# A change to a kernel

A Trainium2 kernel in Tile for eight cores. Each change is traced through the code before it is run; then its result is given, and at the end why.

## The inputs

From the reference program:

~~~python
D_MODEL = 1024
BATCH = 1
SEQ = 512
DEPTH = 2
N_MIXERS = 2
N_MLSTM_LAYERS = (DEPTH + 1) // 2
N_CONV_LAYERS = DEPTH // 2
M_HEADS = 4
M_DV = D_MODEL // M_HEADS
M_DQK = M_DV // 2
M_QK_WIDTH = 2 * M_HEADS * M_DQK
M_V_WIDTH = M_HEADS * M_DV
M_IN_WIDTH = M_QK_WIDTH + M_V_WIDTH + M_V_WIDTH + 2 * M_HEADS
M_CONV_K = 4
M_CHUNK = 64
FGATE_BIAS = 3.0
C_KERNEL = 31
D_FF = 2816
F_CONV_K = 3
EPS = 1e-6
kernel_name = "hybrid_mlstm_conformer_convffn"
_first_inputs = setup_float32
_narrow_inputs = setup_float32
~~~

The reference program's inputs, by name, type and shape, before any split over the cores:

~~~text
x: bfloat16 [1, 512, 1024]
norm_mix: bfloat16 [2, 1024]
norm_ffn: bfloat16 [2, 1024]
norm_final: bfloat16 [1024]
m_w_in: bfloat16 [1, 1024, 3080]
m_conv_w: bfloat16 [1, 4, 1024]
m_conv_b: bfloat16 [1, 1024]
m_b_gates: bfloat16 [1, 8]
m_head_norm: bfloat16 [1, 1024]
m_w_out: bfloat16 [1, 1024, 1024]
c_w_in: bfloat16 [1, 1024, 2048]
c_b_in: bfloat16 [1, 2048]
c_dw_w: bfloat16 [1, 31, 1024]
c_dw_b: bfloat16 [1, 1024]
c_ln_g: bfloat16 [1, 1024]
c_ln_b: bfloat16 [1, 1024]
c_w_out: bfloat16 [1, 1024, 1024]
c_b_out: bfloat16 [1, 1024]
f_w_up: bfloat16 [2, 1024, 5632]
f_conv_w: bfloat16 [2, 3, 5632]
f_conv_b: bfloat16 [2, 5632]
f_w_down: bfloat16 [2, 2816, 1024]
~~~

## The kernel

This version passes the check below. Lines that stand in the diff are not repeated here, as marked.

~~~python
import math
from concourse import bass, mybir
BF = mybir.dt.bfloat16
F32 = mybir.dt.float32
A = mybir.AluOpType
ACT = mybir.ActivationFunctionType
AX = mybir.AxisListType
ALL = ("core_a", "core_b", "hbm")
EPS = 1e-6
D = 1024
KP = (118, 117, 117)
def input_shard_spec():
    return {
        "norm_ffn": (None, ALL),
        "norm_final": (ALL,),
        "m_head_norm": (None, ALL),
        "m_w_out": (None, None, ALL),
        "c_dw_w": (None, None, ALL),
        "c_dw_b": (None, ALL),
        "c_ln_g": (None, ALL),
        "c_ln_b": (None, ALL),
        "c_w_out": (None, None, ALL),
        "c_b_out": (None, ALL),
        "f_w_down": (None, None, ALL),
    }
def kernel(tc, ins, outs):
    nc = tc.nc
    v, s, g, pe = nc.vector, nc.scalar, nc.gpsimd, nc.tensor
    mm = pe.matmul
    with (
        tc.sbuf_pool(name="cp", bufs=1) as cp,
        tc.sbuf_pool(name="wk", bufs=2) as wk,
        tc.psum_pool(name="pm", bufs=4) as pm,
        tc.psum_pool(name="pb", bufs=2) as pb,
        tc.psum_pool(name="pc", bufs=2) as pc,
    ):
        pid = nc.sync.partition_id()
        pida = nc.scalar.partition_id()
        pidv = nc.vector.partition_id()
        def psum():
            return pm.tile([128, 512], F32, name="mm")
        def psum_b():
            return pb.tile([128, 512], F32, name="bc")
# ... lines 44 to 57 stand in the diff
        FR = [cp.tile([4, 2, 352], BF, name=f"FR{l}") for l in range(2)]
        FT = [cp.tile([118, 2, 3, 4], F32, name=f"FT{l}") for l in range(2)]
        PA = cp.tile([8, 128], BF, name="PA")
        PB = cp.tile([14, 128], BF, name="PB")
        PC = cp.tile([37, 128], BF, name="PC")
        pa = cp.tile([128, 8], F32, name="pa")
        pbt = cp.tile([128, 14], F32, name="pbt")
        pct = cp.tile([128, 37], F32, name="pct")
        bg = cp.tile([128, 8], BF, name="bg")
        gfin = cp.tile([128, 128], BF, name="gfin")
        identb = cp.tile([128, 128], BF, name="identb")
        identf = cp.tile([128, 128], F32, name="identf")
        triu = cp.tile([128, 128], F32, name="triu")
        onesf = cp.tile([128, 128], F32, name="onesf")
# ... lines 72 to 77 stand in the diff
                sem = next(semi)
                raw = src.dtype == BF and src.shape[-1] == 260
                inc = cc.remote_dma_broadcast_einops(
                    dst.bitcast(mybir.dt.int16) if raw else dst, src.bitcast(mybir.dt.int16) if raw else src, remote_sem=sem, repeat=pat)
                cc.wait_inc(sem, inc, acquire=[dst])
            mlp_cm = tc.sbuf_pool(name="ml", bufs=1)
            ml = mlp_cm.__enter__()
            x = ml.tile([128, 4, 1024], BF, name="x")
            wv = ml.tile([128, 8, 264], BF, name="wv")
# ... lines 87 to 123 stand in the diff
            nc.sync.dma_start(out=PC[33:34, :], in_=ins["c_dw_b"][:, :])
# ... lines 125 to 130 stand in the diff
            g.tensor_copy(identb[:], identf[:])
            g.memset(onesf[:], 1.0)
            g.memset(triu[:], 1.0)
            g.affine_select(out=triu[:], in_=triu[:], pattern=[[1, 128]], compare_op=A.is_ge, fill=0.0, base=0, channel_multiplier=-1)
            g.memset(maskb[:], 0.0)
# ... lines 136 to 146 stand in the diff
                v.tensor_copy(dst, p[0:dst.shape[0], 0:n])
# ... lines 148 to 168 stand in the diff
                            in1=pa[:, kk * 4:kk * 4 + 4, None].to_broadcast([128, 4, 128]),
                            op=A.mult,
                        )
# ... lines 172 to 184 stand in the diff
            v.tensor_copy(gf[:], GR[:, :, bass.ds(pidv // 2 + 4, 1)].rearrange("p a o -> p (a o)"))
            lf = ml.tile([128, 4], F32, name="lf")
            e1 = ml.tile([128, 4], F32, name="e1")
            s.activation(e1[:], gf[:], ACT.Abs)
            s.activation(e1[:], e1[:], ACT.Exp, scale=-1.0)
            s.activation(e1[:], e1[:], ACT.Ln, bias=1.0)
            v.scalar_tensor_tensor(out=lf[:], in0=gf[:], scalar=0.0, in1=e1[:], op0=A.min, op1=A.subtract)
            pB = psum_c()
            mm(pB[:, 0:4], lhsT=triu[:], rhs=lf[:], start=True, stop=False, skip_group_check=True)
            for b in range(3):
                mm(pB[:, b + 1:4], lhsT=onesf[:], rhs=lf[:, 0:3 - b], start=False, stop=b == 2, skip_group_check=True)
            Bc = ml.tile([128, 4], F32, name="Bc")
            Ac = ml.tile([128, 4], F32, name="Ac")
            Al = ml.tile([128, 4], F32, name="Al")
            v.tensor_copy(Bc[:], pB[:, 0:4])
            v.tensor_tensor(out=Ac[:], in0=gl[:], in1=Bc[:], op=A.subtract)
            v.tensor_scalar(out=Al[:], in0=Ac[:], scalar1=math.log(128 ** -0.5), scalar2=None, op0=A.add)
            pA = psum_b()
            for a in range(4):
                mm(pA[:, a * 128:(a + 1) * 128], lhsT=Ac[:, a:a + 1].to_broadcast([128, 128]), rhs=identf[:], start=True, stop=True)
            M = ml.tile([128, 512], F32, name="M")
            v.tensor_tensor_scan(out=M[:], data0=pA[:], data1=zer[:], initial=0.0, op0=A.max, op1=A.max)
            Mm = ml.tile([128, 4, 128], F32, name="Mm")
            v.tensor_tensor(out=Mm[:], in0=M[:].rearrange("p (a t) -> p a t", a=4), in1=maskb[:, None, :].to_broadcast([128, 4, 128]), op=A.add)
            E = ml.tile([128, 4, 512], BF, name="E")
            SE = ml.tile([128, 4, 512], BF, name="SE")
            def blocks(h):
                return [(a, max(0, a * 128 - h * 256)) for a in range(2 * h + 2)]
            for h in range(2):
                for a, lo in blocks(h):
                    t0 = h * 256 + lo
                    if t0 == a * 128:
                        s.activation(E[:, a, t0:t0 + 128], Mm[:, a, :], ACT.Exp, scale=-1.0, bias=Al[:, a:a + 1])
                        t0 += 128
                    if t0 < h * 256 + 256:
                        s.activation(E[:, a, t0:h * 256 + 256], M[:, t0:h * 256 + 256], ACT.Exp, scale=-1.0, bias=Al[:, a:a + 1])
            pM = psum_c()
            for a in range(4):
                mm(pM[:, a:a + 1], lhsT=M[0:1, a * 128:(a + 1) * 128], rhs=onesf[0:1, 0:1], start=True, stop=True)
            em = ml.tile([128, 4], F32, name="em")
            v.tensor_tensor(out=em[:], in0=pM[:, 0:4], in1=Bc[:], op=A.add)
            s.activation(em[:], em[:], ACT.Exp, scale=-2.0)
            tcols(pbt[:], PB[:], 14)
# ... lines 228 to 233 stand in the diff
                f = col.dtype == F32
# ... lines 235 to 240 stand in the diff
                for i in range(2):
                    p = psum()
# ... lines 243 to 252 stand in the diff
                        dst = ml.tile([128, 256], BF, name=f"q{h}")
                        v.scalar_tensor_tensor(out=dst[:], in0=th[:], scalar=1.0, in1=acc[:], op0=A.add, op1=A.mult)
                        qk.append(dst[:])
                    else:
                        v.scalar_tensor_tensor(out=kT[:, sl], in0=th[:], scalar=1.0, in1=acc[:], op0=A.add, op1=A.mult)
                po = psum()
# ... lines 259 to 265 stand in the diff
                    mm(p[:, lo:256], lhsT=kT[:, a * 128:(a + 1) * 128], rhs=q[:, lo:256], start=True, stop=True)
                    v.tensor_tensor(out=SE[:, a, h * 256 + lo:h * 256 + 256], in0=p[:, lo:256], in1=E[:, a, h * 256 + lo:h * 256 + 256], op=A.mult)
                nums = []
                bl = blocks(h)
                for o in range(2):
                    p = psum()
                    for n, (a, lo) in enumerate(bl):
                        mm(p[:, lo:256], lhsT=V[:, a, o * 128:(o + 1) * 128], rhs=SE[:, a, h * 256 + lo:h * 256 + 256], start=n == 0, stop=n == len(bl) - 1, skip_group_check=True)
                    nums.append(p)
                sq = []
                for o in range(2):
                    t = wk.tile([128, 256], BF, name=f"sq{o}")
                    s.activation(t[:], nums[o][:, 0:256], ACT.Square)
                    sq.append(t)
                pd = psum_c()
                for a2 in range(2):
                    a = 2 * h + a2
                    for b in range(a + 1):
                        mm(pd[:, a2:a2 + 1], lhsT=SE[:, b, a * 128:(a + 1) * 128], rhs=onesb[:], start=b == 0, stop=b == a)
                for a2 in range(2):
                    for o in range(2):
                        mm(pd[:, 2 + a2:3 + a2], lhsT=sq[o][:, a2 * 128:(a2 + 1) * 128], rhs=onesb[:], start=o == 0, stop=o == 1)
                dc = wk.tile([128, 4], F32, name="dc")
                v.tensor_copy(dc[:], pd[:, 0:4])
                mx = wk.tile([128, 2], F32, name="mx")
                v.tensor_tensor(out=mx[:], in0=dc[:, 0:2], in1=dc[:, 0:2], op=A.mult)
                v.tensor_tensor(out=mx[:], in0=mx[:], in1=em[:, 2 * h:2 * h + 2], op=A.max)
                v.scalar_tensor_tensor(out=mx[:], in0=mx[:], scalar=256 * EPS, in1=dc[:, 2:4], op0=A.mult, op1=A.add)
                rs = wk.tile([128, 2], BF, name="rs")
                g.tensor_tensor(out=rs[:], in0=mx[:], in1=ndh[:, 0:2], op=A.pow)
                G = wk.tile([128, 256], F32, name="G")
                v.scalar_tensor_tensor(out=G[:], in0=tho[:], scalar=1.0, in1=nums[0][:, 0:256], op0=A.add, op1=A.mult)
                pr = bcast2(rs)
                P = wk.tile([128, 256], BF, name="P")
                v.scalar_tensor_tensor(out=P[:], in0=G[:], scalar=hn8[:, 0:1], in1=pr[:, 0:256], op0=A.mult, op1=A.mult)
                allgather(agP[h][:], P[:])
            def send_x(i, h, gcol):
                sl = slice(h * 256, h * 256 + 256)
                xg = wk.tile([128, 260], BF, name="xg")
                sq = wk.tile([128, 256], BF, name="sqx")
                s.activation(sq[:], xr[:, sl], ACT.Square)
                s.activation(xg[:, 0:256], xr[:, sl], ACT.Copy, scale=gcol)
                p = psum_c()
# ... lines 309 to 329 stand in the diff
                for a2 in range(2):
                    a = 2 * h + a2
                    mm(p[:, a2 * 128:(a2 + 1) * 128], lhsT=xo[:, a, :], rhs=identb[:], start=a2 == 0, stop=False, skip_group_check=True)
                for k in range(8):
# ... lines 334 to 340 stand in the diff
                    for u in range(2):
                        p = psum()
                        for k in range(8):
                            mm(p[0:n, 0:258], lhsT=up[l][:, k, u, j::3], rhs=B[:, k, 0:258], start=k == 0, stop=k == 7)
                        w = FT[l]
                        acc = wk.tile([118, 256], F32 if u == 0 else BF, name=f"acc{u}")
                        s.activation(acc[0:n], p[0:n, 2:258], ACT.Identity, scale=w[0:n, u, j, 2:3], bias=w[0:n, u, j, 3:4])
                        for t in range(2):
                            v.scalar_tensor_tensor(out=acc[0:n], in0=p[0:n, t:t + 256], scalar=w[0:n, u, j, t:t + 1], in1=acc[0:n], op0=A.mult, op1=A.add)
                        res.append(acc)
                    th = wk.tile([118, 256], BF, name="thf")
                    s.activation(th[0:n], res[0][0:n], ACT.Tanh)
                    si = wk.tile([118, 256], BF, name="sif")
# ... lines 354 to 360 stand in the diff
                    for j in range(3):
                        c = (u * 3 + j) * 4
                        mm(pp[0:KP[j], c:c + 4], lhsT=FR[l][:, u, j::3], rhs=identb[0:4, 0:4], start=True, stop=True)
                v.tensor_scalar(out=FT[l][0:117, 0], in0=pp[0:117, 0:12].rearrange("p (j t) -> p j t", j=3), scalar1=0.5, scalar2=None, op0=A.mult)
                v.tensor_copy(FT[l][0:117, 1], pp[0:117, 12:24].rearrange("p (j t) -> p j t", j=3))
                v.tensor_scalar(out=FT[l][96:118, 0, 0], in0=pp[96:118, 0:4], scalar1=0.5, scalar2=None, op0=A.mult)
                v.tensor_copy(FT[l][96:118, 1, 0], pp[96:118, 12:16])
            def ffn_down0(h):
                sl = slice(h * 256, h * 256 + 256)
# ... lines 370 to 418 stand in the diff
                    for k in range(8):
                        mm(p[:, 0:256], lhsT=cin[:, k, u, :], rhs=B[:, k, 2:258], start=k == 0, stop=k == 7)
                    ps.append(p)
                th = wk.tile([128, 256], BF, name="thc")
                s.activation(th[:], ps[1][:, 0:256], ACT.Tanh, scale=0.5, bias=pch[:, 1:2])
# ... lines 424 to 430 stand in the diff
                    mm(p[:, 0:256], lhsT=diag[:, t, :], rhs=U[:, h * 256 + t:h * 256 + t + 256], start=t == 0, stop=t == 30)
                s.activation(Y[h][:], p[:, 0:256], ACT.Identity, bias=pct[:, 33:34])
                sq = wk.tile([128, 256], F32, name="sqc")
                s.activation(sq[:], p[:, 0:256], ACT.Square, bias=pct[:, 33:34])
                pd = psum_c()
                for a in range(2):
                    mm(pd[:, a:a + 1], lhsT=Y[h][:, a * 128:(a + 1) * 128], rhs=onesf[:, 0:1], start=True, stop=True)
                    mm(pd[:, 2 + a:3 + a], lhsT=sq[:, a * 128:(a + 1) * 128], rhs=onesf[:, 0:1], start=True, stop=True)
                sc = wk.tile([128, 4], F32, name="sc")
                v.tensor_copy(sc[:], pd[:, 0:4])
                allgather(agS[h][:], sc[:])
            def conf_c(h):
                st = wk.tile([128, 4], F32, name="stc")
                v.tensor_reduce(out=st[:], in_=agS[h][:].rearrange("p r a -> p a r"), op=A.add, axis=AX.X)
                v.tensor_scalar(out=st[:], in0=st[:], scalar1=1.0 / D, scalar2=None, op0=A.mult)
# ... lines 446 to 454 stand in the diff
                v.tensor_tensor(out=zz[:], in0=Y[h][:], in1=p[:, 0:256], op=A.mult)
                v.tensor_tensor(out=zz[:], in0=zz[:], in1=p[:, 256:512], op=A.add)
                th = wk.tile([128, 256], BF, name="thc")
                s.activation(th[:], zz[:], ACT.Tanh, scale=lnh[:, 0:1], bias=lnh[:, 1:2])
                v.tensor_scalar(out=zz[:], in0=zz[:], scalar1=lnh[:, 0:1], scalar2=lnh[:, 1:2], op0=A.mult, op1=A.add)
                z = wk.tile([128, 256], BF, name="z")
                v.scalar_tensor_tensor(out=z[:], in0=th[:], scalar=1.0, in1=zz[:], op0=A.add, op1=A.mult)
                allgather(agZ[h][:], z[:])
            def conf_d(h):
                sl = slice(h * 256, h * 256 + 256)
                p = psum()
                for k in range(8):
                    mm(p[:, 0:256], lhsT=cout[:, k, :], rhs=agZ[h][:, k, :], start=k == 0, stop=k == 7)
                v.scalar_tensor_tensor(out=xr[:, sl], in0=p[:, 0:256], scalar=pct[:, 36:37], in1=xr[:, sl], op0=A.add, op1=A.add)
            norm_x(1, 0)
            conf_a(0)
            conf_b(0)
            norm_x(1, 1)
            conf_a(1)
            conf_b(1)
# ... lines 475 to 483 stand in the diff
            ffn_up(1, 2, 1)
            def final(h):
                xf = wk.tile([128, 260], BF, name="xf")
                st = wk.tile([128, 2], F32, name="stf")
                for a in range(2):
                    t0 = a * 128
                    p = psum()
# ... lines 491 to 509 stand in the diff
                    outq.append((h * 2 + a, O[:, a]))
            outq = []
            final(0)
            final(1)
            emit(0)
            emit(1)
        for a, O in outq:
            nc.sync.dma_start(out=outs[0][0, a * 128:(a + 1) * 128, :], in_=O.rearrange("p r d -> p (r d)"))
        l1_cm.__exit__(None, None, None)
~~~

## The check

Each version is built for the chip and then run in the instruction-level simulator with its race detector on. The run must end, and the outputs must be finite and agree with the reference within bounds. A version can fail by a data race, a semaphore race, a deadlock, NaN or inf, wrong values, a read of memory that it has not written, or a refusal by the build. The simulator fills memory that was never written with NaN and refuses most reads of bytes that still belong to an earlier tile. Tile gives a tile its slot at its first write; tiles of one tag take their slots in the order in which the code first writes them, while other ready work may be reordered; a deadlock over slots is found when the kernel is built.

## Change 1, to the kernel above

~~~diff
--- before.py
+++ after.py
@@ -44,14 +44,22 @@
         def psum_c():
             return pc.tile([128, 512], F32, name="sm")
         agP = [cp.tile([128, 8, 256], BF, name=f"agP{h}") for h in range(2)]
-        agX = [[cp.tile([128, 8, 262], BF, name=f"agX{i}{h}") for h in range(2)] for i in range(3)]
-        agH = [[cp.tile([118, 3, 8, 256], BF, name=f"agH{i}{h}") for h in range(2)] for i in range(2)]
+        agX = [cp.tile([128, 8, 262], BF, name=f"agX{h}") for h in range(2)]
+        agH = [cp.tile([118, 3, 8, 256], BF, name=f"agH{h}") for h in range(2)]
         agS = [cp.tile([128, 8, 4], F32, name=f"agS{h}") for h in range(2)]
         agZ = [cp.tile([128, 8, 256], BF, name=f"agZ{h}") for h in range(2)]
         agF = [cp.tile([128, 8, 260], BF, name=f"agF{h}") for h in range(2)]
-        bufs = agP + [t for r in agX for t in r] + [t for r in agH for t in r] + agS + agZ + agF
-        up = [cp.tile([128, 8, 2, 352], BF, name="up0"), None]
-        dn = [cp.tile([118, 8, 3, 128], BF, name="dn0"), None]
+        bufs = agP + agX + agH + agS + agZ + agF
+        up = [cp.tile([128, 8, 2, 352], BF, name=f"up{l}") for l in range(2)]
+        dn = [cp.tile([118, 8, 3, 128], BF, name=f"dn{l}") for l in range(2)]
+        cin = cp.tile([128, 8, 2, 128], BF, name="cin")
+        cout = cp.tile([128, 8, 128], BF, name="cout")
+        diag = cp.tile([128, 31, 128], BF, name="diag")
+        U = cp.tile([128, 542], BF, name="U")
+        Y = [cp.tile([128, 256], F32, name=f"Y{h}") for h in range(2)]
+        rb0 = cp.tile([128, 515], BF, name="rb0")
+        pch = cp.tile([128, 2], F32, name="pch")
+        lnh = cp.tile([128, 2], F32, name="lnh")
         wout = cp.tile([128, 8, 128], BF, name="wout")
         xo = cp.tile([128, 4, 128], BF, name="xo")
         xr = cp.tile([128, 512], F32, name="xr")
@@ -72,6 +80,8 @@
         onesb = cp.tile([128, 1], BF, name="onesb")
         maskb = cp.tile([128, 128], F32, name="maskb")
         zer = cp.tile([128, 512], BF, name="zer")
+        halo0 = cp.tile([128, 8, 2], BF, name="halo0")
+        halo = [cp.tile([128, 8, 2], BF, name=f"halo{i + 1}") for i in range(3)]
         with tc.collective(replica_groups=[list(range(8))], shared_outs=[b[:] for b in bufs], sems=26) as cc:
             semi = iter(cc.sems)
             def allgather(dst, src, pat="R p f -> S p R f"):
@@ -87,37 +97,25 @@
             wq = ml.tile([128, 8, 3, 128], BF, name="wq")
             hT = ml.tile([128, 8, 515], BF, name="hT")
             V = ml.tile([128, 4, 256], BF, name="V")
+            s.preload_act_table_set("natural_log_exp_and_others")
+            win = ins["m_w_in"][0].rearrange("(k p) c -> p k c", p=128)
+            cw, cb = ins["m_conv_w"][0], ins["m_conv_b"]
+            nc.scalar.dma_start(out=PA[:], in_=ins["norm_mix"][0].rearrange("(k p) -> k p", p=128))
             for a in range(4):
                 nc.sync.dma_start(out=x[:, a, :], in_=ins["x"][0, a * 128:(a + 1) * 128, :])
-            win = ins["m_w_in"][0].rearrange("(k p) c -> p k c", p=128)
-            nc.scalar.dma_start(out=PA[:], in_=ins["norm_mix"][0].rearrange("(k p) -> k p", p=128))
-            nc.scalar.dma_start(out=wv[:, :, 0:128], in_=win[:, :, bass.ds(pida * 128 + 1024, 128)])
-            nc.scalar.dma_start(out=wv[:, :, 128:256], in_=win[:, :, bass.ds((pida // 2) * 256 - (pida % 2) * 128 + 1152, 128)])
-            nc.scalar.dma_start(out=wv[:, :, 256:264], in_=win[:, :, 3072:3080])
+            nc.sync.dma_start(out=wv[:, :, 256:264], in_=win[:, :, 3072:3080])
+            nc.sync.dma_start(out=wv[:, :, 0:256], in_=win[:, :, bass.ds((pid // 2) * 256 + 1024, 256)])
             nc.sync.dma_start(out=wq[:, :, 0, :], in_=win[:, :, bass.ds((pid // 2) * 128, 128)])
             nc.sync.dma_start(out=wq[:, :, 1, :], in_=win[:, :, bass.ds((pid // 2) * 128 + 512, 128)])
-            cw, cb = ins["m_conv_w"][0], ins["m_conv_b"]
-            nc.sync.dma_start(out=PB[0:4, :], in_=cw[:, bass.ds((pid // 2) * 128, 128)])
-            nc.sync.dma_start(out=PB[4:5, :], in_=cb[:, bass.ds((pid // 2) * 128, 128)])
-            nc.sync.dma_start(out=PB[5:9, :], in_=cw[:, bass.ds((pid // 2) * 128 + 512, 128)])
-            nc.sync.dma_start(out=PB[9:10, :], in_=cb[:, bass.ds((pid // 2) * 128 + 512, 128)])
-            nc.sync.dma_start(out=PB[10:11, :], in_=ins["m_head_norm"][:, :])
-            nc.sync.dma_start(out=PB[11:13, :], in_=ins["norm_ffn"][:, :])
-            nc.sync.dma_start(out=PB[13:14, :], in_=ins["norm_mix"][1:2, bass.ds(pid * 128, 128)])
-            nc.sync.dma_start(out=bg[:], in_=ins["m_b_gates"][0:1, :].to_broadcast([128, 8]))
             nc.sync.dma_start(out=wq[:, :, 2, :], in_=win[:, :, bass.ds(pid * 128 + 2048, 128)])
-            nc.sync.dma_start(out=xo[:], in_=ins["x"][0].rearrange("(a p) d -> p a d", p=128)[:, :, bass.ds(pid * 128, 128)])
-            nc.sync.dma_start(out=wout[:], in_=ins["m_w_out"][0].rearrange("(k p) c -> p k c", p=128))
-            def load_ffn(l, up_t, dn_t):
-                wu = ins["f_w_up"][l].rearrange("(k p) (u c) -> p k u c", p=128, u=2)
-                for u in range(2):
-                    nc.sync.dma_start(out=up_t[:, :, u, :], in_=wu[:, :, u, bass.ds(pid * 352, 352)])
-                nc.sync.dma_start(out=FR[l][0:3], in_=ins["f_conv_w"][l].rearrange("t (u c) -> t u c", u=2)[:, :, bass.ds(pid * 352, 352)])
-                nc.sync.dma_start(out=FR[l][3:4], in_=ins["f_conv_b"][l:l + 1].rearrange("t (u c) -> t u c", u=2)[:, :, bass.ds(pid * 352, 352)])
-                wd = ins["f_w_down"][l].rearrange("(r c) d -> c r d", r=8)
-                nc.sync.dma_start(out=dn_t[0:117], in_=wd[0:351].rearrange("(p j) r d -> p r j d", j=3))
-                nc.sync.dma_start(out=dn_t[117:118, :, 0, :], in_=wd[351:352])
-            load_ffn(0, up[0], dn[0])
+            nc.scalar.dma_start(out=bg[:], in_=ins["m_b_gates"][0:1, :].to_broadcast([128, 8]))
+            nc.scalar.dma_start(out=PB[0:4, :], in_=cw[:, bass.ds((pida // 2) * 128, 128)])
+            nc.scalar.dma_start(out=PB[4:5, :], in_=cb[:, bass.ds((pida // 2) * 128, 128)])
+            nc.scalar.dma_start(out=PB[5:9, :], in_=cw[:, bass.ds((pida // 2) * 128 + 512, 128)])
+            nc.scalar.dma_start(out=PB[9:10, :], in_=cb[:, bass.ds((pida // 2) * 128 + 512, 128)])
+            nc.scalar.dma_start(out=PB[10:11, :], in_=ins["m_head_norm"][:, :])
+            nc.scalar.dma_start(out=PB[11:13, :], in_=ins["norm_ffn"][:, :])
+            nc.scalar.dma_start(out=PB[13:14, :], in_=ins["norm_mix"][1:2, bass.ds(pida * 128, 128)])
             nc.sync.dma_start(out=PC[0:1, :], in_=ins["c_b_in"][:, bass.ds(pid * 128, 128)])
             nc.sync.dma_start(out=PC[1:2, :], in_=ins["c_b_in"][:, bass.ds(pid * 128 + 1024, 128)])
             nc.sync.dma_start(out=PC[2:33, :], in_=ins["c_dw_w"][0])
@@ -125,6 +123,23 @@
             nc.sync.dma_start(out=PC[34:35, :], in_=ins["c_ln_g"][:, :])
             nc.sync.dma_start(out=PC[35:36, :], in_=ins["c_ln_b"][:, :])
             nc.sync.dma_start(out=PC[36:37, :], in_=ins["c_b_out"][:, :])
+            nc.sync.dma_start(out=xo[:], in_=ins["x"][0].rearrange("(a p) d -> p a d", p=128)[:, :, bass.ds(pid * 128, 128)])
+            nc.sync.dma_start(out=wout[:], in_=ins["m_w_out"][0].rearrange("(k p) c -> p k c", p=128))
+            def load_ffn(l, up_t, dn_t):
+                nc.sync.dma_start(out=FR[l][0:3], in_=ins["f_conv_w"][l].rearrange("t (u c) -> t u c", u=2)[:, :, bass.ds(pid * 352, 352)])
+                nc.sync.dma_start(out=FR[l][3:4], in_=ins["f_conv_b"][l:l + 1].rearrange("t (u c) -> t u c", u=2)[:, :, bass.ds(pid * 352, 352)])
+                wu = ins["f_w_up"][l].rearrange("(k p) (u c) -> p k u c", p=128, u=2)
+                for u in range(2):
+                    nc.sync.dma_start(out=up_t[:, :, u, :], in_=wu[:, :, u, bass.ds(pid * 352, 352)])
+                wd = ins["f_w_down"][l].rearrange("(r c) d -> c r d", r=8)
+                nc.sync.dma_start(out=dn_t[0:117], in_=wd[0:351].rearrange("(p j) r d -> p r j d", j=3))
+                nc.sync.dma_start(out=dn_t[117:118, :, 0, :], in_=wd[351:352])
+            load_ffn(0, up[0], dn[0])
+            ci = ins["c_w_in"][0].rearrange("(k p) (u c) -> p k u c", p=128, u=2)
+            for u in range(2):
+                nc.sync.dma_start(out=cin[:, :, u, :], in_=ci[:, :, u, bass.ds(pid * 128, 128)])
+            nc.sync.dma_start(out=cout[:], in_=ins["c_w_out"][0].rearrange("(k p) c -> p k c", p=128))
+            load_ffn(1, up[1], dn[1])
             nc.sync.dma_start(out=gfin[:], in_=ins["norm_final"][:].rearrange("(o d) -> o d", o=1).to_broadcast([128, 128]))
             g.memset(identf[:], 0.0)
             g.affine_select(out=identf[:], in_=identf[:], pattern=[[-1, 128]], compare_op=A.not_equal, fill=1.0, base=0, channel_multiplier=1)
@@ -136,11 +151,12 @@
             g.affine_select(out=maskb[:], in_=maskb[:], pattern=[[1, 128]], compare_op=A.is_ge, fill=1e30, base=0, channel_multiplier=-1)
             g.memset(onesb[:], 1.0)
             g.memset(zer[:], 0.0)
+            g.memset(hT[:, :, 0:3], 0.0)
             ndh = cp.tile([128, 4], F32, name="ndh")
             g.memset(ndh[:], -0.5)
-            g.memset(hT[:, :, 0:3], 0.0)
-            for i in range(3):
-                g.memset(agX[i][0][:, :, 0:2], 0.0)
+            g.memset(halo0[:], 0.0)
+            g.memset(rb0[:, 0:3], 0.0)
+            g.memset(U[:, 0:30], 0.0)
             def tcols(dst, src, n):
                 p = psum_c()
                 mm(p[:, 0:n], lhsT=src, rhs=identb[0:n, 0:n], start=True, stop=True)
@@ -148,21 +164,15 @@
             tcols(pa[:], PA[:], 8)
             ssq = ml.tile([128, 4], F32, name="ssq")
             r0 = ml.tile([128, 4], F32, name="r0")
+            r0b = ml.tile([128, 4], BF, name="r0b")
             for a in range(4):
                 junk = ml.tile([128, 1024], BF, name="junk", bufs=2)
-                if a % 2 == 0:
-                    v.scalar_tensor_tensor(out=junk[:], in0=x[:, a, :], scalar=1.0, in1=x[:, a, :], op0=A.mult, op1=A.mult, accum_out=ssq[:, a:a + 1])
-                else:
-                    s.activation(junk[:], x[:, a, :], ACT.Square, accum_out=ssq[:, a:a + 1])
-                v.tensor_scalar(out=r0[:, a:a + 1], in0=ssq[:, a:a + 1], scalar1=1.0 / D, scalar2=EPS, op0=A.mult, op1=A.add)
-                g.tensor_tensor(out=r0[:, a:a + 1], in0=r0[:, a:a + 1], in1=ndh[:, 0:1], op=A.pow)
-                dr = wk.tile([128, 128], BF, name="dr")
-                v.tensor_scalar(out=dr[:], in0=identb[:], scalar1=r0[:, a:a + 1], scalar2=None, op0=A.mult)
+                s.activation(junk[:], x[:, a, :], ACT.Square, scale=1.0 / 32, accum_out=ssq[:, a:a + 1])
                 for kk in range(2):
                     p = psum()
                     for k in range(4):
-                        mm(p[:, k * 128:(k + 1) * 128], lhsT=x[:, a, (kk * 4 + k) * 128:(kk * 4 + k + 1) * 128], rhs=dr[:], start=True, stop=True)
-                    if kk == 0 or a == 3:
+                        mm(p[:, k * 128:(k + 1) * 128], lhsT=x[:, a, (kk * 4 + k) * 128:(kk * 4 + k + 1) * 128], rhs=identb[:], start=True, stop=True)
+                    if not (kk == 1 and a >= 2):
                         v.tensor_tensor(
                             out=hT[:, kk * 4:kk * 4 + 4, 3 + a * 128:3 + (a + 1) * 128],
                             in0=p[:].rearrange("p (k t) -> p k t", k=4),
@@ -172,13 +182,17 @@
                     else:
                         for k in range(4):
                             s.activation(hT[:, kk * 4 + k, 3 + a * 128:3 + (a + 1) * 128], p[:, k * 128:(k + 1) * 128], ACT.Copy, scale=pa[:, kk * 4 + k:kk * 4 + k + 1])
+            g.tensor_scalar(out=ssq[:], in0=ssq[:], scalar1=EPS, scalar2=None, op0=A.add)
+            g.tensor_tensor(out=r0[:], in0=ssq[:], in1=ndh[:, 0:r0[:].shape[-1]], op=A.pow)
+            v.tensor_copy(r0b[:], r0[:])
             GR = ml.tile([128, 4, 8], F32, name="GR")
             for a in range(4):
                 p = psum()
                 for k in range(8):
                     mm(p[:, 0:264], lhsT=hT[:, k, 3 + a * 128:3 + (a + 1) * 128], rhs=wv[:, k, :], start=k == 0, stop=k == 7)
-                s.activation(V[:, a, :], p[:, 0:256], ACT.Copy)
-                v.tensor_tensor(out=GR[:, a, :], in0=p[:, 256:264], in1=bg[:], op=A.add)
+                v.scalar_tensor_tensor(out=GR[:, a, :], in0=p[:, 256:264], scalar=r0[:, a:a + 1], in1=bg[:], op0=A.mult, op1=A.add)
+                s.activation(V[:, a, 0:128], p[:, bass.ds((pida % 2) * 128, 128)], ACT.Copy, scale=r0[:, a:a + 1])
+                s.activation(V[:, a, 128:256], p[:, bass.ds(128 - (pida % 2) * 128, 128)], ACT.Copy, scale=r0[:, a:a + 1])
             gl = ml.tile([128, 4], F32, name="gl")
             gf = ml.tile([128, 4], F32, name="gf")
             v.tensor_copy(gl[:], GR[:, :, bass.ds(pidv // 2, 1)].rearrange("p a o -> p (a o)"))
@@ -228,6 +242,8 @@
             pbh = cp.tile([128, 10], F32, name="pbh")
             v.tensor_scalar(out=pbh[:], in0=pbt[:, 0:10], scalar1=0.5, scalar2=None, op0=A.mult)
             hn8 = cp.tile([128, 1], F32, name="hn8")
+            g32 = cp.tile([128, 3], F32, name="g32")
+            v.tensor_scalar(out=g32[:], in0=pbt[:, 11:14], scalar1=32.0, scalar2=None, op0=A.mult)
             v.tensor_scalar(out=hn8[:], in0=pbt[:, 10:11], scalar1=8.0, scalar2=None, op0=A.mult)
             def bcast2(col, n=2):
                 p = psum_b()
@@ -235,6 +251,8 @@
                 for a in range(n):
                     mm(p[:, a * 128:(a + 1) * 128], lhsT=col[:, a:a + 1].to_broadcast([128, 128]), rhs=identf[:] if f else identb[:], start=True, stop=True)
                 return p
+            p = bcast2(r0b, 4)
+            v.tensor_copy(rb0[:, 3:515], p[:])
             def mlstm(h):
                 sl = slice(h * 256, h * 256 + 256)
                 qk = []
@@ -243,10 +261,12 @@
                     for k in range(8):
                         mm(p[:, 0:259], lhsT=wq[:, k, i, :], rhs=hT[:, k, h * 256:h * 256 + 259], start=k == 0, stop=k == 7)
                     acc = wk.tile([128, 256], F32, name="acc")
+                    qs = wk.tile([128, 259], F32, name="qs")
+                    v.tensor_tensor(out=qs[:], in0=p[:, 0:259], in1=rb0[:, h * 256:h * 256 + 259], op=A.mult)
                     o = i * 5
-                    s.activation(acc[:], p[:, 3:259], ACT.Identity, scale=pbh[:, o + 3:o + 4], bias=pbh[:, o + 4:o + 5])
+                    s.activation(acc[:], qs[:, 3:259], ACT.Identity, scale=pbh[:, o + 3:o + 4], bias=pbh[:, o + 4:o + 5])
                     for t in range(3):
-                        v.scalar_tensor_tensor(out=acc[:], in0=p[:, t:t + 256], scalar=pbh[:, o + t:o + t + 1], in1=acc[:], op0=A.mult, op1=A.add)
+                        v.scalar_tensor_tensor(out=acc[:], in0=qs[:, t:t + 256], scalar=pbh[:, o + t:o + t + 1], in1=acc[:], op0=A.mult, op1=A.add)
                     th = wk.tile([128, 256], BF, name="th")
                     s.activation(th[:], acc[:], ACT.Tanh)
                     if i == 0:
@@ -259,7 +279,9 @@
                 for k in range(8):
                     mm(po[:, 0:256], lhsT=wq[:, k, 2, :], rhs=hT[:, k, 3 + h * 256:3 + h * 256 + 256], start=k == 0, stop=k == 7)
                 tho = wk.tile([128, 256], BF, name="tho")
-                s.activation(tho[:], po[:, 0:256], ACT.Tanh, scale=0.5)
+                os = wk.tile([128, 256], F32, name="os")
+                v.tensor_tensor(out=os[:], in0=po[:, 0:256], in1=rb0[:, 3 + h * 256:259 + h * 256], op=A.mult)
+                s.activation(tho[:], os[:], ACT.Tanh, scale=0.5)
                 q = qk[0]
                 for a, lo in blocks(h):
                     p = psum()
@@ -309,21 +331,24 @@
                 for a in range(2):
                     mm(p[:, a:a + 1], lhsT=sq[:, a * 128:(a + 1) * 128], rhs=onesb[:], start=True, stop=True)
                 v.tensor_copy(xg[:, 256:260].bitcast(F32), p[:, 0:2])
-                allgather(agX[i][h][:, :, 2:262], xg[:])
+                allgather(agX[h][:, :, 2:262], xg[:])
             def norm_x(i, h):
-                B = agX[i][h]
+                B = agX[h]
                 st = wk.tile([128, 2], F32, name="st")
                 v.tensor_reduce(out=st[:], in_=B[:, :, 258:262].bitcast(F32).rearrange("p r a -> p a r"), op=A.add, axis=AX.X)
-                v.tensor_scalar(out=st[:], in0=st[:], scalar1=1.0 / D, scalar2=EPS, op0=A.mult, op1=A.add)
                 rx = wk.tile([128, 2], BF, name="rx")
-                g.tensor_tensor(out=rx[:], in0=st[:], in1=ndh[:, 0:2], op=A.pow)
+                g.tensor_scalar(out=st[:], in0=st[:], scalar1=EPS * D, scalar2=None, op0=A.add)
+                g.tensor_tensor(out=rx[:], in0=st[:], in1=ndh[:, 0:rx[:].shape[-1]], op=A.pow)
                 p = bcast2(rx)
                 rb = wk.tile([128, 256], BF, name="rb")
                 s.activation(rb[:], p[:, 0:256], ACT.Copy)
-                if h == 1:
-                    v.tensor_copy(B[:, :, 0:2], agX[i][0][:, :, 256:258])
                 for c in range(2):
                     v.tensor_tensor(out=B[:, c * 4:c * 4 + 4, 2:258], in0=B[:, c * 4:c * 4 + 4, 2:258], in1=rb[:, None, :].to_broadcast([128, 4, 256]), op=A.mult)
+                if h == 0:
+                    v.tensor_copy(halo[i][:], B[:, :, 256:258])
+                    v.tensor_copy(B[:, :, 0:2], halo0[:])
+                else:
+                    v.tensor_copy(B[:, :, 0:2], halo[i][:])
             def outproj(h):
                 sl = slice(h * 256, h * 256 + 256)
                 p = psum()
@@ -334,7 +359,7 @@
                     mm(p[:, 0:256], lhsT=wout[:, k, :], rhs=agP[h][:, k, :], start=False, stop=k == 7, skip_group_check=True)
                 v.tensor_copy(xr[:, sl], p[:, 0:256])
             def ffn_up(l, i, h):
-                B = agX[i][h]
+                B = agX[h]
                 for j in range(3):
                     n = KP[j]
                     res = []
@@ -354,7 +379,7 @@
                     v.scalar_tensor_tensor(out=si[0:n], in0=th[0:n], scalar=1.0, in1=res[0][0:n], op0=A.add, op1=A.mult)
                     hd = wk.tile([118, 256], BF, name="hd", bufs=3)
                     v.tensor_tensor(out=hd[0:n], in0=si[0:n], in1=res[1][0:n], op=A.mult)
-                    allgather(agH[l][h][0:n, j], hd[0:n])
+                    allgather(agH[h][0:n, j], hd[0:n])
             def ffn_params(l):
                 pp = psum_c()
                 for u in range(2):
@@ -370,49 +395,35 @@
                 p = psum()
                 for j in range(3):
                     for r in range(8):
-                        mm(p[:, 0:256], lhsT=dn[0][0:KP[j], r, j, :], rhs=agH[0][h][0:KP[j], j, r, :], start=j == 0 and r == 0, stop=j == 2 and r == 7)
+                        mm(p[:, 0:256], lhsT=dn[0][0:KP[j], r, j, :], rhs=agH[h][0:KP[j], j, r, :], start=j == 0 and r == 0, stop=j == 2 and r == 7)
                 v.tensor_tensor(out=xr[:, sl], in0=p[:, 0:256], in1=xr[:, sl], op=A.add)
             kT = ml.tile([128, 512], BF, name="kT")
             mlstm(0)
+            tcols(pct[:], PC[:], 37)
+            for t in range(31):
+                g.tensor_scalar(out=diag[:, t, :], in0=identb[:], scalar1=pct[:, 2 + t:3 + t], scalar2=None, op0=A.mult)
+            v.tensor_scalar(out=pch[:], in0=pct[:, 0:2], scalar1=0.5, scalar2=None, op0=A.mult)
+            v.tensor_scalar(out=lnh[:], in0=pct[:, 34:36], scalar1=0.5, scalar2=None, op0=A.mult)
+            ffn_params(0)
+            ffn_params(1)
             mlstm(1)
             mlp_cm.__exit__(None, None, None)
             l1_cm = tc.sbuf_pool(name="l1", bufs=1)
             l1 = l1_cm.__enter__()
-            up[1] = l1.tile([128, 8, 2, 352], BF, name="up1")
-            dn[1] = l1.tile([118, 8, 3, 128], BF, name="dn1")
-            cin = l1.tile([128, 8, 2, 128], BF, name="cin")
-            cout = l1.tile([128, 8, 128], BF, name="cout")
-            diag = l1.tile([128, 31, 128], BF, name="diag")
-            U = l1.tile([128, 542], BF, name="U")
-            ci = ins["c_w_in"][0].rearrange("(k p) (u c) -> p k u c", p=128, u=2)
-            for u in range(2):
-                nc.sync.dma_start(out=cin[:, :, u, :], in_=ci[:, :, u, bass.ds(pid * 128, 128)])
-            nc.sync.dma_start(out=cout[:], in_=ins["c_w_out"][0].rearrange("(k p) c -> p k c", p=128))
-            load_ffn(1, up[1], dn[1])
-            ffn_params(0)
             outproj(0)
-            send_x(0, 0, pbt[:, 11:12])
+            send_x(0, 0, g32[:, 0:1])
             outproj(1)
-            send_x(0, 1, pbt[:, 11:12])
-            tcols(pct[:], PC[:], 37)
-            pch = l1.tile([128, 2], F32, name="pch")
-            v.tensor_scalar(out=pch[:], in0=pct[:, 0:2], scalar1=0.5, scalar2=None, op0=A.mult)
-            lnh = l1.tile([128, 2], F32, name="lnh")
-            v.tensor_scalar(out=lnh[:], in0=pct[:, 34:36], scalar1=0.5, scalar2=None, op0=A.mult)
-            v.memset(U[:, 0:30], 0.0)
-            for t in range(31):
-                g.tensor_scalar(out=diag[:, t, :], in0=identb[:], scalar1=pct[:, 2 + t:3 + t], scalar2=None, op0=A.mult)
+            send_x(0, 1, g32[:, 0:1])
             norm_x(0, 0)
             ffn_up(0, 0, 0)
             norm_x(0, 1)
             ffn_up(0, 0, 1)
             ffn_down0(0)
-            send_x(1, 0, pbt[:, 13:14])
+            send_x(1, 0, g32[:, 2:3])
             ffn_down0(1)
-            send_x(1, 1, pbt[:, 13:14])
-            ffn_params(1)
+            send_x(1, 1, g32[:, 2:3])
             def conf_a(h):
-                B = agX[1][h]
+                B = agX[h]
                 ps = []
                 for u in range(2):
                     p = psum()
@@ -424,7 +435,6 @@
                 a1 = wk.tile([128, 256], F32, name="a1")
                 s.activation(a1[:], ps[0][:, 0:256], ACT.Identity, scale=0.5, bias=pch[:, 0:1])
                 v.scalar_tensor_tensor(out=U[:, 30 + h * 256:286 + h * 256], in0=th[:], scalar=1.0, in1=a1[:], op0=A.add, op1=A.mult)
-            Y = [l1.tile([128, 256], F32, name=f"Y{h}") for h in range(2)]
             def conf_b(h):
                 p = psum()
                 for t in range(31):
@@ -446,9 +456,9 @@
                 va = wk.tile([128, 2], F32, name="va")
                 v.tensor_tensor(out=va[:], in0=st[:, 0:2], in1=st[:, 0:2], op=A.mult)
                 v.scalar_tensor_tensor(out=va[:], in0=st[:, 2:4], scalar=EPS, in1=va[:], op0=A.add, op1=A.subtract)
-                v.tensor_scalar(out=va[:], in0=va[:], scalar1=EPS, scalar2=None, op0=A.max)
                 rc = wk.tile([128, 4], F32, name="rc")
-                g.tensor_tensor(out=rc[:, 0:2], in0=va[:], in1=ndh[:, 0:2], op=A.pow)
+                g.tensor_scalar(out=va[:], in0=va[:], scalar1=EPS, scalar2=None, op0=A.max)
+                g.tensor_tensor(out=rc[:, 0:2], in0=va[:], in1=ndh[:, 0:rc[:, 0:2].shape[-1]], op=A.pow)
                 v.scalar_tensor_tensor(out=rc[:, 2:4], in0=st[:, 0:2], scalar=-1.0, in1=rc[:, 0:2], op0=A.mult, op1=A.mult)
                 p = bcast2(rc, 4)
                 zz = wk.tile([128, 256], F32, name="zz")
@@ -475,9 +485,9 @@
             conf_c(0)
             conf_c(1)
             conf_d(0)
-            send_x(2, 0, pbt[:, 12:13])
+            send_x(2, 0, g32[:, 1:2])
             conf_d(1)
-            send_x(2, 1, pbt[:, 12:13])
+            send_x(2, 1, g32[:, 1:2])
             norm_x(2, 0)
             ffn_up(1, 2, 0)
             norm_x(2, 1)
@@ -491,19 +501,19 @@
                     mm(p[:, 0:128], lhsT=xr[:, h * 256 + t0:h * 256 + t0 + 128], rhs=identf[:], start=True, stop=False)
                     for j in range(3):
                         for r in range(8):
-                            mm(p[:, 0:128], lhsT=agH[1][h][0:KP[j], j, r, t0:t0 + 128], rhs=dn[1][0:KP[j], r, j, :], start=False, stop=j == 2 and r == 7)
+                            mm(p[:, 0:128], lhsT=agH[h][0:KP[j], j, r, t0:t0 + 128], rhs=dn[1][0:KP[j], r, j, :], start=False, stop=j == 2 and r == 7)
                     sq = wk.tile([128, 128], BF, name="sqf")
                     s.activation(sq[:], p[:, 0:128], ACT.Square, accum_out=st[:, a:a + 1])
-                    v.tensor_tensor(out=xf[:, t0:t0 + 128], in0=p[:, 0:128], in1=gfin[:], op=A.mult)
+                    v.scalar_tensor_tensor(out=xf[:, t0:t0 + 128], in0=p[:, 0:128], scalar=32.0, in1=gfin[:], op0=A.mult, op1=A.mult)
                 v.tensor_copy(xf[:, 256:260].bitcast(F32), st[:])
                 allgather(agF[h][:], xf[:])
             def emit(h):
                 F = agF[h]
                 st = wk.tile([128, 2], F32, name="ste")
                 v.tensor_reduce(out=st[:], in_=F[:, :, 256:260].bitcast(F32).rearrange("p r a -> p a r"), op=A.add, axis=AX.X)
-                v.tensor_scalar(out=st[:], in0=st[:], scalar1=1.0 / D, scalar2=EPS, op0=A.mult, op1=A.add)
                 rf = wk.tile([128, 2], F32, name="rf")
-                g.tensor_tensor(out=rf[:], in0=st[:], in1=ndh[:, 0:2], op=A.pow)
+                g.tensor_scalar(out=st[:], in0=st[:], scalar1=EPS * D, scalar2=None, op0=A.add)
+                g.tensor_tensor(out=rf[:], in0=st[:], in1=ndh[:, 0:rf[:].shape[-1]], op=A.pow)
                 O = l1.tile([128, 2, 8, 128], BF, name="O", bufs=2)
                 for a in range(2):
                     v.tensor_scalar(out=O[:, a], in0=F[:, :, a * 128:(a + 1) * 128], scalar1=rf[:, a:a + 1], scalar2=None, op0=A.mult)
~~~

### Trace

1. Hunks in order.
 - Tiles: `agX` goes from six buffers to two, `agH` from four to two. `up1`, `dn1`, `cin`, `cout`, `diag`, `U`, `Y`, `pch`, `lnh` move into `cp`, and `rb0`, `halo0`, `halo` are new.
 - Loads: reordered over the SP and ACT queues. `wv` takes a whole head's 256 columns. An activation table preload is added.
 - Memsets: `agX` columns 0:2 are no longer cleared; `halo0`, `rb0[:, 0:3]`, `U[:, 0:30]` are.
 - First norm: `hT` is left unnormalised, and `r0` is applied to the gates, V, q, k and the output gate through `rb0`, `qs`, `os`.
 - `g32`: the factor 32 replaces `1/D` in the later norms.
 - `norm_x`: the halo passes through `halo[i]`.
 - `ffn_params`, `diag`, `pct`: moved between `mlstm(0)` and `mlstm(1)`.
 - Final and emit: 32.0 in the product and `EPS * D` in the sum.

2. Space per partition. `agX` falls from 6·4192 = 25152 to 8384 bytes and `agH` from 4·12288 = 49152 to 24576, together 41344 freed. Added to `cp`: 11264 + 6144 + 4096 + 2048 + 7936 + 1084 + 2048 + 1030, about 35650, plus some 160 for halos and small columns. In `wk`, `qs` (2·1036) and `os` (2·1024) come in while `dr` (2·256) goes. The net change while `ml` is open is still a decrease, about 2 KB. `l1` now holds only `O`.

3. Semaphores. Each `allgather` takes `next(semi)`: `agP` 2, `agX` 3·2, `agH` 2·2·3, `agS` 2, `agZ` 2, `agF` 2, which is 26, matching `sems=26`. Sharing a buffer does not share a semaphore, so no wait can be met by another round's increments.

4. Can a fast core A write round 1 of `agX[0]` into core B while B still reads round 0? A's `send_x(1, 0, ...)` reads `xr` after `ffn_down0(0)`, whose matmuls read all r of `agH[0]` for j = 0, 1, 2. Those wait for B's three `hd` sends. B's `hd` for j = 2 comes from `mm(... rhs=B[:, k, 0:258] ...)`, its last matmul on that buffer. The reduce over 258:262 feeds `rx`, which those matmuls need through the scaled B. So the matmul and statistics reads precede A's send by a data chain.

5. Is `v.tensor_copy(halo[i][:], B[:, :, 256:258])` also covered, having no data path to `hd` of half 0? It becomes ready with the second multiply, on VectorE, and the code writes it before the copy to `B[:, :, 0:2]` that the first `ffn_up` matmul needs. The `hd` multiply is a much later VectorE instruction, and the Trainium skill's PSUM page gives that queue strict FIFO. Only a scheduler that deferred a ready, earlier copy past the whole of `ffn_up` could break this; the written order gives no cause for it. In addition, `halo[i]` feeds `norm_x(i, 1)`.

6. Round 2 of `agX[0]`: `send_x(2, 0, ...)` follows `conf_d(0)`, which reads `agZ[0]` from all cores. B's `z` derives from `Y[0]`, from `U`, from both `conf_a(0)` matmul groups. For half 1 the same chain runs through `agZ[1]` and `conf_a(1)`, and round 1 of half 1 runs through `agH[1]`. Each crossing is paid for by a receipt from every peer.

7. `agH[0]` in layer 1: A's `ffn_up(1, 2, 0)` needs `norm_x(2, 0)`, hence B's `send_x(2, 0)`, which reads B's `xr` after B's `ffn_down0(0)` had consumed `agH[0]`. Half 1 has the same chain through `xr[:, 256:512]`. Both rounds are ordered. Row 117 is unwritten for j = 1, 2, but `KP[j]` = 117 keeps every read off it.

8. Who writes `agX[h][:, :, 0:2]` now? For h = 0 `halo0`, zeroed by GpSimd, is copied after the multiply; for h = 1 `halo[i]` is. Remote data lands in 2:262, so the bytes are disjoint. `halo[i]` takes columns 256:258 after scaling, the two tokens before half 1. Every matmul of `ffn_up` follows the copy to `B[:, :, 0:2]` by tile dependency.

9. First norm by numbers. `Square` with scale 1/32 gives the sum of x²/1024, the mean; adding EPS and the power −0.5 give `r0`. V is `p·r0`, with tokens on partitions, so the per-partition scale fits. Gates: `p·r0 + bg`, right order. q and k: `qs = p[:, 0:259] * rb0[:, h*256:h*256+259]`. For h = 0 the columns 0:3 are zero in both `hT` and `rb0`; token 0 is at column 3 in both. For h = 1 the range is 256:515, the end of `rb0`. `os` uses 3:259 and 259:515. The scaling precedes the convolution, as it must across tokens. `rb0` carries bf16 rounding, the width `hT` had anyway.

10. `bcast2(r0b, 4)` yields row-broadcast columns a·128 + j = `r0[j, a]` in one bank of 512 fp32, copied to `rb0[:, 3:515]` by VectorE. `r0b` is written by `v.tensor_copy` beforehand. The odd bf16 start is element aligned, which the Trainium skill's SBUF page allows.

11. V's column order. Formerly columns 0:128 were the core's own half and 128:256 the other. Now `wv` holds the head in natural order, and the ACT copies read at `(pida % 2) * 128` and `128 - (pida % 2) * 128`: even core 0 then 128, odd core 128 then 0. The same order results. `pida` belongs to ScalarE, which issues both. Gate columns 256:264 are unmoved. Subtracting an expression from an int rests on the expression class, whose lines are not printed.

12. Later norms: 32·g·x·(Σ + 1024·EPS)^−0.5 equals g·x/√(Σ/1024 + EPS). `g32` columns 0, 1, 2 are `pbt` 11, 12, 13; the sends use 0, 2, 1 for rounds 0, 1, 2, formerly 11, 13, 12. `final` multiplies by 32.0 and `emit` uses the same sum. Consistent.

13. Operands. GpSimd's new operations (`ssq`, `st`, `va`) touch SBUF only, and `diag` reads `pct` in SBUF. Each new VectorE instruction has at most one PSUM tensor. The moved `tcols` and `ffn_params` take `sm` tiles one after another, each evacuated before long, so two slots suffice. `hT` now uses `identb` where `dr` stood, transposing x exactly. `preload_act_table_set` names a set that the Trainium skill's ScalarE page lists; its effect in the builder is not printed.

14. Weighing. No certain fault emerged. The riskiest new access is the remote write of a later round into `agX[0]` and `agX[1]`, closed by the reads of `agH[h]` and `agZ[h]` from all peers before each `send_x`; the side read by the halo copy is the thinnest link. Second come the two builder calls whose definitions are not printed. The forecast is a pass.

Verdict before the run: it passes the check (chance of passing: 80 in 100).

### Result

The version passed the check.

## Why change 1 passed

A near version was refused by the build:

~~~text
AssertionError: tensor_scalar on nc.gpsimd: op0=add and op1=pow must each be one of bypass, add, subtract, mult, max, min, is_equal, is_gt, is_ge, is_le, is_lt, the Pool engine's TENSOR_SCALAR op set (neuron-cc: NCC_IXCG966 "Instruction engine check failed (Pool)"; a bit-vector op pair is a Vector-engine-only form there, NCC_IBIR766). not_equal and the bit-vector ops run on nc.vector.tensor_scalar; divide, pow, mod and abs_max on neither engine's tensor_scalar
~~~

From that version to this one (the hunks that bear on the fault; one other is left out):

~~~diff
--- before.py
+++ after.py
@@ -181,5 +183,6 @@
                         for k in range(4):
                             s.activation(hT[:, kk * 4 + k, 3 + a * 128:3 + (a + 1) * 128], p[:, k * 128:(k + 1) * 128], ACT.Copy, scale=pa[:, kk * 4 + k:kk * 4 + k + 1])
-            g.tensor_scalar(out=r0[:], in0=ssq[:], scalar1=EPS, scalar2=-0.5, op0=A.add, op1=A.pow)
+            g.tensor_scalar(out=ssq[:], in0=ssq[:], scalar1=EPS, scalar2=None, op0=A.add)
+            g.tensor_tensor(out=r0[:], in0=ssq[:], in1=ndh[:, 0:r0[:].shape[-1]], op=A.pow)
             v.tensor_copy(r0b[:], r0[:])
             GR = ml.tile([128, 4, 8], F32, name="GR")
@@ -312,5 +315,5 @@
                 v.scalar_tensor_tensor(out=mx[:], in0=mx[:], scalar=256 * EPS, in1=dc[:, 2:4], op0=A.mult, op1=A.add)
                 rs = wk.tile([128, 2], BF, name="rs")
-                g.tensor_scalar(out=rs[:], in0=mx[:], scalar1=-0.5, scalar2=None, op0=A.pow)
+                g.tensor_tensor(out=rs[:], in0=mx[:], in1=ndh[:, 0:2], op=A.pow)
                 G = wk.tile([128, 256], F32, name="G")
                 v.scalar_tensor_tensor(out=G[:], in0=tho[:], scalar=1.0, in1=nums[0][:, 0:256], op0=A.add, op1=A.mult)
@@ -335,5 +338,6 @@
                 v.tensor_reduce(out=st[:], in_=B[:, :, 258:262].bitcast(F32).rearrange("p r a -> p a r"), op=A.add, axis=AX.X)
                 rx = wk.tile([128, 2], BF, name="rx")
-                g.tensor_scalar(out=rx[:], in0=st[:], scalar1=EPS * D, scalar2=-0.5, op0=A.add, op1=A.pow)
+                g.tensor_scalar(out=st[:], in0=st[:], scalar1=EPS * D, scalar2=None, op0=A.add)
+                g.tensor_tensor(out=rx[:], in0=st[:], in1=ndh[:, 0:rx[:].shape[-1]], op=A.pow)
                 p = bcast2(rx)
                 rb = wk.tile([128, 256], BF, name="rb")
@@ -454,5 +458,6 @@
                 v.scalar_tensor_tensor(out=va[:], in0=st[:, 2:4], scalar=EPS, in1=va[:], op0=A.add, op1=A.subtract)
                 rc = wk.tile([128, 4], F32, name="rc")
-                g.tensor_scalar(out=rc[:, 0:2], in0=va[:], scalar1=EPS, scalar2=-0.5, op0=A.max, op1=A.pow)
+                g.tensor_scalar(out=va[:], in0=va[:], scalar1=EPS, scalar2=None, op0=A.max)
+                g.tensor_tensor(out=rc[:, 0:2], in0=va[:], in1=ndh[:, 0:rc[:, 0:2].shape[-1]], op=A.pow)
                 v.scalar_tensor_tensor(out=rc[:, 2:4], in0=st[:, 0:2], scalar=-1.0, in1=rc[:, 0:2], op0=A.mult, op1=A.mult)
                 p = bcast2(rc, 4)
@@ -508,5 +513,6 @@
                 v.tensor_reduce(out=st[:], in_=F[:, :, 256:260].bitcast(F32).rearrange("p r a -> p a r"), op=A.add, axis=AX.X)
                 rf = wk.tile([128, 2], F32, name="rf")
-                g.tensor_scalar(out=rf[:], in0=st[:], scalar1=EPS * D, scalar2=-0.5, op0=A.add, op1=A.pow)
+                g.tensor_scalar(out=st[:], in0=st[:], scalar1=EPS * D, scalar2=None, op0=A.add)
+                g.tensor_tensor(out=rf[:], in0=st[:], in1=ndh[:, 0:rf[:].shape[-1]], op=A.pow)
                 O = l1.tile([128, 2, 8, 128], BF, name="O", bufs=2)
                 for a in range(2):
~~~

The build is where this version could most easily have broken: the inverse square roots sit on GpSimd. By the near version's message, each op of a Pool `tensor_scalar` must come from a listed set that holds `add` and `max` but not `pow`. Five of the near version's Pool `tensor_scalar` calls ask for `pow`, as in `g.tensor_scalar(out=r0[:], in0=ssq[:], scalar1=EPS, scalar2=-0.5, op0=A.add, op1=A.pow)`. This version keeps `A.add` or `A.max` in `tensor_scalar` and takes the power with `g.tensor_tensor(... in1=ndh[:, 0:r0[:].shape[-1]], op=A.pow)`, where `g.memset(ndh[:], -0.5)` fills the exponent. The kernel before the change already used that form, so `pow` in a Pool `tensor_tensor` was known to build.

The other risk is one `agX[h]` and one `agH[h]` for several rounds. A push may land only after every receiver has finished with the earlier bytes. `cc.wait_inc(sem, inc, acquire=[dst])` makes this core's, not a peer's, later accesses of `dst` wait, so in this kernel the order against the peers must come from data. It does: `send_x(1, 0, ...)` reads `xr` after `ffn_down0(0)` has read `agH[0]` from all eight cores, and each peer's `hd` comes after its matmuls on `agX[0]`. `agZ[h]` does the same before round 2.

On a chip. No chip run of this version is shown, and a pass in the simulator leaves that open.

The trace in hindsight. The forecast was right. Steps 3, 4, 6 and 7 decided the buffer sharing; 26 sends against `sems=26` recounts correctly. Step 13 tested GpSimd operands only for memory ("touch SBUF only") and did not check the ops, which is where the near version failed. Step 2's "net change while `ml` is open is still a decrease, about 2 KB" follows from its own figures: 41344 less about 35810 is 5534, and `wk` adds 2072 + 2048 − 512 = 3608, leaving about 1.9 KB, so the sum holds. Step 5 rested on a guess about the scheduler for the `halo` copy. Steps 11 and 13 left the `128 - (pida % 2) * 128` expression and `preload_act_table_set` open; the pass settles that both build.

To carry over. When arithmetic moves to or is fused on GpSimd, check each op against that instruction's own op set; when one gather buffer serves several rounds, trace the data from every peer's last read to the next send.
